# A change to a kernel

A Trainium2 kernel in Tile for eight cores. Each change is traced through the code before it is run; then its result is given, and at the end why.

## The inputs

From the reference program:

~~~python
D_MODEL = 1024
BATCH = 1
SEQ = 1024
DEPTH = 1
D_MIX = 2 * D_MODEL
D_SSM = D_MIX // 2
SSM_HEAD_DIM = 64
SSM_HEADS = D_SSM // SSM_HEAD_DIM
SSM_GROUPS = 2
SSM_HEADS_PER_GROUP = SSM_HEADS // SSM_GROUPS
D_STATE = 128
D_CONV = 5
CHUNK = 128
D_XBC = D_SSM + 2 * SSM_GROUPS * D_STATE
D_ATTN = D_MIX - D_SSM
ATTN_HEADS = 8
ATTN_HEAD_DIM = D_ATTN // ATTN_HEADS // 2
ATTN_V_DIM = 2 * ATTN_HEAD_DIM
Q_BLOCK = 128
D_IN_PROJ = D_SSM + D_XBC + 2 * SSM_HEADS + 4 * D_ATTN
ALPHA = (2.0 * DEPTH) ** 0.25
BETA = (8.0 * DEPTH) ** -0.25
LN_EPS = 1e-5
RMS_EPS = 1e-5
kernel_name = "hybrid_ssd_diffattn_deepnorm_encoder"
_first_inputs = setup_float32
_narrow_inputs = setup_float32
~~~

The reference program's inputs, by name, type and shape, before any split over the cores:

~~~text
x: bfloat16 [1, 1024, 1024]
ln_emb_g: bfloat16 [1024]
ln_emb_b: bfloat16 [1024]
w_in: bfloat16 [1, 1024, 6688]
conv_w: bfloat16 [1, 5, 1536]
conv_b: bfloat16 [1, 1536]
A_log_fwd: bfloat16 [1, 16]
A_log_bwd: bfloat16 [1, 16]
dt_bias_fwd: bfloat16 [1, 16]
dt_bias_bwd: bfloat16 [1, 16]
D_skip: bfloat16 [1, 16]
ssm_norm_g: bfloat16 [1, 1024]
lambda_q1: bfloat16 [1, 64]
lambda_k1: bfloat16 [1, 64]
lambda_q2: bfloat16 [1, 64]
lambda_k2: bfloat16 [1, 64]
subln_g: bfloat16 [1, 128]
w_out: bfloat16 [1, 2048, 1024]
ln_g: bfloat16 [1, 1024]
ln_b: bfloat16 [1, 1024]
~~~

## The kernel

This version passes the check below.

~~~python
import numpy as np
import ml_dtypes
import concourse.bass as bass
from concourse import mybir
AF = mybir.ActivationFunctionType
ALU = mybir.AluOpType
AX = mybir.AxisListType
BF = mybir.dt.bfloat16
F32 = mybir.dt.float32
ALLC = ("core_a", "core_b", "hbm")
GROUPS = [list(range(8))]
ALPHA = 2.0 ** 0.25
EPS = 1e-5
LAM_INIT = 0.8 - 0.6
GUARD = 3600.0
def input_shard_spec():
    return {
        "x": (None, ALLC, None),
        "A_log_fwd": (None, ALLC),
        "A_log_bwd": (None, ALLC),
        "dt_bias_fwd": (None, ALLC),
        "dt_bias_bwd": (None, ALLC),
        "D_skip": (None, ALLC),
    }
def _const_tables():
    pos = np.arange(1024)
    blk, off = pos // 128, pos % 128
    qrow = np.zeros((64, 1024), np.float32)
    for i in range(8):
        ind = (blk == i).astype(np.float32)
        qrow[i] = ind
        qrow[8 + i] = ind
        qrow[16 + i] = ind * off
    krow = np.zeros((8, 64, 1024), np.float32)
    dtile = np.zeros((8, 128, 128), np.float32)
    ar = np.arange(128)
    for h in range(8):
        slope = 2.0 ** -(h + 1)
        for i in range(8):
            s = np.sign(i - blk).astype(np.float32)
            krow[h, i] = -slope * s * 128 * (i - blk)
            krow[h, 8 + i] = slope * s * off
            krow[h, 16 + i] = -slope * s
        krow[h, 32:40] = 1.0
        dtile[h] = -slope * np.abs(ar[:, None] - ar[None, :])
    up = (ar[:, None] <= ar[None, :]).astype(np.float32)
    lo = (ar[:, None] >= ar[None, :]).astype(np.float32)
    misc = np.concatenate([np.eye(128, dtype=np.float32), up, lo, ((ar[:, None] % 32) == np.arange(8)[None, :]).astype(np.float32)], axis=1)
    b = ml_dtypes.bfloat16
    return qrow.astype(b), krow.astype(b), dtile.astype(b), misc.astype(b), np.concatenate([np.eye(128, dtype=np.float32), up, lo, np.ones((128, 128), np.float32)], axis=1)
def kernel(tc, ins, outs):
    nc = tc.nc
    out = outs[0]
    qrow_n, krow_n, dtile_n, misc_n, miscf_n = _const_tables()
    qrow_d = nc.inline_tensor(qrow_n, name="c_qrow")
    krow_d = nc.inline_tensor(krow_n, name="c_krow")
    dtile_d = nc.inline_tensor(dtile_n, name="c_dtile")
    misc_d = nc.inline_tensor(misc_n, name="c_misc")
    miscf_d = nc.inline_tensor(miscf_n, name="c_miscf")
    scr = nc.dram_tensor("scr_rows", [32, 128], F32)
    x, w_in, w_out = ins["x"], ins["w_in"], ins["w_out"]
    pid = nc.sync.partition_id()
    grp = pid // 4
    vpid = nc.vector.partition_id()
    import contextlib
    with contextlib.ExitStack() as st:
        pool = st.enter_context(tc.sbuf_pool(name="sb", bufs=1))
        wk = st.enter_context(tc.sbuf_pool(name="wk", bufs=2))
        pa = st.enter_context(tc.psum_pool(name="pa", bufs=2))
        pb = st.enter_context(tc.psum_pool(name="pb", bufs=4))
        st.enter_context(nc.allow_non_contiguous_dma(reason="column slices"))
        st.enter_context(nc.allow_low_precision(reason="bf16 kernel"))
        SHARE = {"res": "xt", "xt": "xt", "E": "g8b", "sq2": "pT0", "us": "g2", "R0": "ga4", "R1": "ga5","R2":"ga6","R3":"ga7", "fin": "hT", "hw": "g4a", "H0": "g4a", "H1": "wxs", "wbc": "g4b", "wqk": "g4c", "xe": "g4b", "usq": "g4c",
                 "bca": "g8", "rows": "g8", "dg": "g4d", "cbm": "g4d", "wtm": "g6", "yt": "g6", "xp": "g2", "u": "g2", "uT": "hTr0", "xsT": "g2c", "yT": "g2c"}
        def T(name, shape, dt=BF):
            return pool.tile(shape, dt, name=name, tag=SHARE.get(name, name))
        def PA(dt=F32):
            return pa.tile([128, 1024], dt, name="psa", tag="A")
        def PB(shape, dt=F32):
            return pb.tile(shape, dt, name="psb", tag="B")
        ms = tc.manual_schedule()
        st.enter_context(ms)
        xt = T("xt", [128, 1024])
        nc.sync.dma_start(out=xt[:], in_=x[0, :, :])
        smr = T("smr", [64, 128])
        nc.scalar.dma_start(out=smr[0:8, :], in_=ins["ln_emb_g"][:].rearrange("(k p) -> k p", p=128))
        nc.scalar.dma_start(out=smr[8:16, :], in_=ins["ln_emb_b"][:].rearrange("(k p) -> k p", p=128))
        cmisc = T("cmisc", [128, 392])
        nc.scalar.dma_start(out=cmisc[:], in_=misc_d[:, :])
        ident, upm, lom = cmisc[:, 0:128], cmisc[:, 128:256], cmisc[:, 256:384]
        bmask = cmisc[:, 384:392]
        smc = T("smc", [32, 128])
        def wslice(col, n=128):
            return w_in[0, :, bass.ds(col, n)].rearrange("(k p) c -> p k c", p=128)
        wxs = T("wxs", [128, 8, 128])
        nc.sync.dma_start(out=wxs[:], in_=wslice(1024 + 128 * pid))
        wbc = T("wbc", [128, 8, 256])
        nc.sync.dma_start(out=wbc[:, :, 0:128], in_=wslice(2048 + 128 * grp))
        nc.sync.dma_start(out=wbc[:, :, 128:256], in_=wslice(2304 + 128 * grp))
        for j, col in enumerate((128 * pid, 1024 + 128 * grp, 1280 + 128 * grp)):
            nc.sync.dma_start(out=smc[5 * j:5 * j + 5, :], in_=ins["conv_w"][0, :, bass.ds(col, 128)])
            nc.sync.dma_start(out=smc[15 + j:16 + j, :], in_=ins["conv_b"][0:1, bass.ds(col, 128)])
        neghalf = T("neghalf", [128, 8], F32)
        nc.gpsimd.memset(neghalf[:], -0.5)
        hT = T("hT", [128, 10, 8, 128])
        nc.gpsimd.memset(hT[:, 0], 0.0)
        nc.gpsimd.memset(hT[:, 9], 0.0)
        va = T("va", [128, 8, 130])
        nc.gpsimd.memset(va[:, :, 128:130], 1.0)
        oq = T("oq", [128, 4])
        nc.gpsimd.memset(oq[:], 0.0)
        nc.gpsimd.memset(oq[:, 0:1], 1.0)
        nc.gpsimd.memset(oq[:, 3:4], 1.0)
        mx32 = T("mx32", [32, 32], F32)
        nc.gpsimd.memset(mx32[:], 0.0)
        xp = T("xp", [128, 1028])
        nc.gpsimd.memset(xp[:, 0:2], 0.0)
        nc.gpsimd.memset(xp[:, 1026:1028], 0.0)
        def rsqrt(dst, src, n, scale):
            tmp = wk.tile([128, n], F32, name="rs_t%d" % n)
            nc.vector.tensor_scalar(tmp[:], src, scale, EPS, op0=ALU.mult, op1=ALU.add)
            nc.gpsimd.tensor_tensor(dst, tmp[:], neghalf[:, 0:n], op=ALU.pow)
        st1 = T("st1", [128, 2, 6], F32)
        mv1 = T("mv1", [128, 2], F32)
        rs1 = T("rs1", [128, 1], F32)
        for i in range(2):
            nc.vector.bn_stats(st1[:, i, :], xt[:, i * 512:(i + 1) * 512])
        nc.vector.bn_aggr(mv1[:], st1[:].rearrange("p a b -> p (a b)"))
        rsqrt(rs1[:], mv1[:, 1:2], 1, 1.0)
        pwm = PA()
        for i in range(10):
            nc.tensor.matmul(pwm[:, 0:512], lhsT=hT[:, 0, 0, :], rhs=hT[:, 0, 0:4, :], start=True, stop=True)
        pgb = PB([128, 64], BF)
        nc.tensor.transpose(pgb[:, 0:16], smr[0:16, :], ident[0:16, 0:16])
        gb = T("gb", [128, 16], F32)
        nc.vector.tensor_copy(gb[:], pgb[:, 0:16])
        xn = T("xn", [128, 1024])
        hTr = [T("hTr%d" % q, [128, 4, 128]) for q in range(2)]
        ptx = [PB([128, 512], BF) for q in range(2)]
        for s in range(2):
            nc.vector.tensor_scalar(xn[:, s * 512:(s + 1) * 512], xt[:, s * 512:(s + 1) * 512], mv1[:, 0:1], rs1[:], op0=ALU.subtract, op1=ALU.mult)
            for k in range(4):
                nc.tensor.transpose(ptx[s][:, k * 128:(k + 1) * 128], xn[:, (4 * s + k) * 128:(4 * s + k + 1) * 128], ident)
        for k in range(4):
            nc.vector.tensor_scalar(hTr[0][:, k, :], ptx[0][:, k * 128:(k + 1) * 128], gb[:, k:k + 1], gb[:, 8 + k:9 + k], op0=ALU.mult, op1=ALU.add)
            nc.scalar.activation(hTr[1][:, k, :], ptx[1][:, k * 128:(k + 1) * 128], AF.Identity, bias=gb[:, 12 + k:13 + k], scale=gb[:, 4 + k:5 + k])
        NCH = 4
        ch = [hT[:, 1:9, 2 * s:2 * s + 2, :].rearrange("p r k t -> p r (k t)") for s in range(NCH)]
        with tc.collective(replica_groups=GROUPS, shared_outs=list(ch), sems=NCH) as cc:
            for s in range(NCH):
                n = cc.remote_dma_broadcast_einops(ch[s], hTr[s // 2][:, 2 * (s % 2):2 * (s % 2) + 2, :].rearrange("p k t -> p (k t)"), remote_sem=cc.sems[s], repeat="R p f -> S p R f")
                cc.wait_inc(cc.sems[s], n, acquire=[ch[s]])
        psm = PB([128, 64], BF)
        nc.tensor.transpose(psm[:, 0:18], smc[0:18, :], ident[0:18, 0:18])
        cwc = T("cwc", [128, 18], F32)
        nc.vector.tensor_copy(cwc[:], psm[:, 0:18])
        wqk = T("wqk", [128, 8, 256])
        wtm = T("wtm", [128, 8, 384])
        wdt = T("wdt", [128, 8, 32])
        nc.gpsimd.tensor_copy(wdt[0:1, 0, 0:1], hT[0:1, 1, 0, 0:1])
        dg = T("dg", [128, 3, 5, 128])
        for j in (0, 1, 2):
            for k in range(5):
                nc.gpsimd.tensor_scalar(dg[:, j, k, :], ident, cwc[:, 5 * j + k:5 * j + k + 1], 1.0, op0=ALU.mult, op1=ALU.mult)
        nc.sync.dma_start(out=wdt[:], in_=w_in[0, :, 2560:2592].rearrange("(k p) c -> p k c", p=128))
        par = T("par", [128, 10])
        for j, n in enumerate(("A_log_fwd", "A_log_bwd", "dt_bias_fwd", "dt_bias_bwd", "D_skip")):
            nc.sync.dma_start(out=par[:, 2 * j:2 * j + 2], in_=ins[n][0:1, :].to_broadcast([128, 2]))
        nc.sync.dma_start(out=wqk[:, :, 0:128], in_=wslice(2592 + 128 * pid))
        cmf = T("cmf", [128, 512], F32)
        nc.sync.dma_start(out=cmf[:], in_=miscf_d[:, :])
        identf, upf, lof, onesf = (cmf[:, i * 128:(i + 1) * 128] for i in range(4))
        nc.sync.dma_start(out=wqk[:, :, 128:256], in_=wslice(3616 + 128 * pid))
        nc.sync.dma_start(out=wtm[:, :, 0:128], in_=wslice(5664 + 128 * pid))
        nc.sync.dma_start(out=wtm[:, :, 128:256], in_=wslice(0 + 128 * pid))
        nc.sync.dma_start(out=wtm[:, :, 256:384], in_=wslice(4640 + 128 * pid))
        qa = [T("qa0", [128, 1024]), T("qa1", [128, 1024])]
        ka = [T("ka0", [128, 1024]), T("ka1", [128, 1024])]
        def hrhs(k, half):
            return hT[:, 1 + 4 * half:5 + 4 * half, k, :]
        psx = PA()
        for s in range(4):
            for half in range(2):
                for k in range(2 * s, 2 * s + 2):
                    nc.tensor.matmul(psx[:, half * 512:(half + 1) * 512], lhsT=wxs[:, k, :], rhs=hrhs(k, half), start=(k == 0), stop=(k == 7))
        w4 = vpid % 4
        hw = T("hw", [128, 8, 260])
        for s in range(2):
            ks = slice(4 * s, 4 * s + 4)
            for a in range(2):
                nc.vector.tensor_copy(hw[:, ks, 2 + a * 128:130 + a * 128], hT[:, bass.ds(2 * w4 + 1 + a, 1), ks, :].rearrange("p r k t -> p (r k) t"))
            nc.vector.tensor_copy(hw[:, ks, 0:2], hT[:, bass.ds(2 * w4, 1), ks, 126:128].rearrange("p r k t -> p (r k) t"))
            nc.vector.tensor_copy(hw[:, ks, 258:260], hT[:, bass.ds(2 * w4 + 3, 1), ks, 0:2].rearrange("p r k t -> p (r k) t"))
        nc.scalar.copy(xp[:, 2:514], psx[:, 0:512])
        nc.scalar.copy(xp[:, 514:1026], psx[:, 512:1024])
        wd4 = T("wd4", [128, 8, 4])
        nc.vector.tensor_copy(wd4[:].rearrange("p k (d h) -> p k d h", d=2),
                              wdt[:].rearrange("p k (d h) -> p k d h", d=2)[:, :, :, bass.ds(2 * vpid, 2)])
        psd = PB([128, 512])
        psdv = psd[:, 0:32].rearrange("p (t j) -> p t j", j=4)
        for t in range(8):
            for k in range(8):
                nc.tensor.matmul(psdv[:, t, :], lhsT=hT[:, 1 + t, k, :], rhs=wd4[:, k, :], start=(k == 0), stop=(k == 7))
        nc.scalar.preload_act_table_set("natural_log_exp_and_others")
        dtx = T("dtx", [128, 4, 8], F32)
        nc.vector.tensor_tensor(dtx[:], psd[:, 0:32].rearrange("p (t j) -> p j t", j=4), par[:, 4:8].unsqueeze(2).to_broadcast([128, 4, 8]), op=ALU.add)
        dta_ = T("dtabs", [128, 32], F32)
        dtxf = dtx[:].rearrange("p a b -> p (a b)")
        nc.vector.scalar_tensor_tensor(dta_[:], in0=dtxf, scalar=-1.0, in1=dtxf, op0=ALU.mult, op1=ALU.max)
        aneg = T("aneg", [128, 4], F32)
        nc.scalar.activation(aneg[:], par[:, 0:4], AF.Exp)
        nc.vector.tensor_scalar(aneg[:], aneg[:], -1.0, None, op0=ALU.mult)
        bcp = T("bcp", [128, 2, 260])
        for j in range(2):
            ps = PB([128, 260])
            for k in range(8):
                nc.tensor.matmul(ps[:], lhsT=wbc[:, k, j * 128:(j + 1) * 128], rhs=hw[:, k, :], start=(k == 0), stop=(k == 7))
            nc.vector.tensor_copy(bcp[:, j, :], ps[:])
        bco = T("bco", [128, 2, 256])
        bca = T("bca", [128, 8, 512])
        bcT = T("bcT", [128, 4, 2, 256])
        vgrp = vpid // 4
        def BT(c):
            return bcT[:, c // 2, 0, (c % 2) * 128:(c % 2) * 128 + 128]
        def CT(c):
            return bcT[:, c // 2, 1, (c % 2) * 128:(c % 2) * 128 + 128]
        xtm = T("xtm", [128, 8, 128])
        btm = T("btm", [128, 8, 128])
        cbm = T("cbm", [128, 2, 8, 128])
        xsT = T("xsT", [128, 1024])
        def bconv(j):
            ps = PB([128, 256])
            for k in range(5):
                nc.tensor.matmul(ps[:], lhsT=dg[:, 1 + j, k, :], rhs=bcp[:, j, k:k + 256], start=(k == 0), stop=(k == 4))
            nc.scalar.activation(bco[:, j, :], ps[:], AF.Silu, bias=cwc[:, 16 + j:17 + j])
        psxc = PA()
        def xconv_mm(half):
            for k in range(5):
                nc.tensor.matmul(psxc[:, half * 512:(half + 1) * 512], lhsT=dg[:, 0, k, :], rhs=xp[:, k + half * 512:k + half * 512 + 512], start=(k == 0), stop=(k == 4))
        def xconv_act():
            nc.scalar.activation(xsT[:], psxc[:], AF.Silu, bias=cwc[:, 15:16])
        def proj_half(ps, j, half, k0=0, k1=8):
            for k in range(k0, k1):
                nc.tensor.matmul(ps[:, half * 512:(half + 1) * 512], lhsT=wqk[:, k, j * 128:(j + 1) * 128], rhs=hrhs(k, half), start=(k == 0), stop=(k == 7))
        nc.scalar.activation(dta_[:], dta_[:], AF.Exp, scale=-1.0)
        nc.scalar.activation(dta_[:], dta_[:], AF.Ln, bias=1.0)
        dt = T("dt", [128, 4, 8], F32)
        dtf = dt[:].rearrange("p a b -> p (a b)")
        nc.vector.scalar_tensor_tensor(dtf, in0=dtxf, scalar=0.0, in1=dta_[:], op0=ALU.max, op1=ALU.add)
        dtA = T("dtA", [128, 4, 8], F32)
        nc.vector.tensor_tensor(dtA[:], dt[:], aneg[:].unsqueeze(2).to_broadcast([128, 4, 8]), op=ALU.mult)
        dtAf = dtA[:].rearrange("p a b -> p (a b)")
        lnd = T("lnd", [128, 32], F32)
        nc.vector.tensor_scalar(lnd[:], dtf, 1e-30, None, op0=ALU.max)
        nc.scalar.activation(lnd[:], lnd[:], AF.Ln)
        xconv_mm(0)
        ps = PB([128, 64])
        nc.tensor.matmul(ps[:, 0:16], lhsT=upf, rhs=dtAf[:, 0:16], start=True, stop=True)
        nc.tensor.matmul(ps[:, 16:32], lhsT=lof, rhs=dtAf[:, 16:32], start=True, stop=True)
        nc.tensor.matmul(ps[:, 32:64], lhsT=onesf, rhs=dtAf, start=True, stop=True)
        cs = T("cs", [128, 64], F32)
        nc.vector.tensor_copy(cs[:], ps[:])
        xconv_mm(1)
        csT = PB([32, 128])
        nc.tensor.transpose(csT[:], cs[:, 0:32], identf)
        csr = T("csr", [32, 128], F32)
        nc.vector.tensor_copy(csr[:], csT[:])
        nc.sync.dma_start(out=scr[:, :], in_=csr[:])
        al = T("al", [128, 32], F32)
        nc.vector.tensor_tensor(al[:], cs[:, 0:32], lnd[:], op=ALU.subtract)
        tmp32 = T("tmp32", [128, 32], F32)
        nc.vector.tensor_tensor(tmp32[:], cs[:, 32:64], al[:], op=ALU.subtract)
        ee = T("ee", [128, 96], F32)
        nc.scalar.activation(ee[:, 64:96], tmp32[:], AF.Exp)
        nc.scalar.activation(ee[:, 0:64], cs[:], AF.Exp)
        ee3 = ee[:].rearrange("p (a c) -> p a c", c=8)
        nc.scalar.preload_act_table_set("silu_and_others")
        bconv(0)
        bconv(1)
        with tc.collective(replica_groups=GROUPS, shared_outs=[bca[:]], sems=1) as cc:
            (r,) = cc.sems
            n = cc.remote_dma_broadcast_einops(bca[:], bco[:].rearrange("p a b -> p (a b)"), remote_sem=r, repeat="R p f -> S p R f")
            cc.wait_inc(r, n, acquire=[bca[:]])
        xconv_act()
        nc.scalar.preload_act_table_set("exp_and_others")
        R = [T("R%d" % j, [128, 8, 128], F32) for j in range(4)]
        scf = scr[:, :].rearrange("a b -> (a b)").unsqueeze(0)
        for j in range(4):
            nc.sync.dma_start(out=R[j][:].rearrange("p a b -> p (a b)"), in_=scf[:, j * 1024:(j + 1) * 1024].to_broadcast([128, 1024]))
        nc.sync.dma_start(out=qa[0][64:128, :], in_=qrow_d[:, :])
        nc.sync.dma_start(out=qa[1][0:64, :], in_=qrow_d[:, :])
        kr = krow_d[bass.ds(pid, 1), :, :].rearrange("a p c -> (a p) c")
        nc.sync.dma_start(out=ka[0][64:128, :], in_=kr)
        nc.sync.dma_start(out=ka[1][0:64, :], in_=kr)
        dtile = T("dtile", [128, 128])
        nc.sync.dma_start(out=dtile[:], in_=dtile_d[bass.ds(pid, 1), :, :].rearrange("a p c -> (a p) c"))
        lqk = T("lqk", [128, 4, 64])
        for j, n in enumerate(("lambda_q1", "lambda_k1", "lambda_q2", "lambda_k2")):
            nc.sync.dma_start(out=lqk[:, j, :], in_=ins[n][0:1, :].to_broadcast([128, 64]))
        smg = T("smg", [16, 128])
        nc.sync.dma_start(out=smg[0:8, :], in_=ins["ssm_norm_g"][0, :].rearrange("(k p) -> k p", p=128))
        nc.sync.dma_start(out=smg[8:9, :], in_=ins["subln_g"][0:1, :])
        rows = T("rows", [128, 4, 1024])
        for j, n in enumerate(("ln_emb_g", "ln_emb_b")):
            nc.sync.dma_start(out=rows[:, j, :], in_=ins[n][:].unsqueeze(0).to_broadcast([128, 1024]))
        for j, n in enumerate(("ln_g", "ln_b")):
            nc.sync.dma_start(out=rows[:, 2 + j, :], in_=ins[n][0:1, :].to_broadcast([128, 1024]))
        wo = T("wo", [128, 16, 1024])
        for j in range(4):
            nc.sync.dma_start(out=wo[:, 4 * j:4 * j + 4, :], in_=w_out[0, 512 * j:512 * (j + 1), :].rearrange("(k p) c -> p k c", p=128))
        def EX(j4):
            for j in range(8):
                jj = 8 * j4 + j
                nc.vector.tensor_scalar(R[j4][:, j, :], R[j4][:, j, :], al[:, jj:jj + 1], lnd[:, jj:jj + 1], op0=ALU.subtract, op1=ALU.min)
        E = T("E", [128, 32, 128])
        def EE(j4):
            nc.scalar.activation(E[:, 8 * j4:8 * j4 + 8, :], R[j4][:], AF.Exp)
        EX(0)
        psq = PA()
        proj_half(psq, 0, 0)
        proj_half(psq, 0, 1)
        ps = PB([128, 1024], BF)
        for c in range(8):
            nc.tensor.transpose(ps[:, c * 128:(c + 1) * 128], xsT[:, c * 128:(c + 1) * 128], ident)
        nc.vector.tensor_copy(xtm[:].rearrange("p c f -> p (c f)"), ps[:])
        xe = T("xe", [128, 8, 2, 128])
        x4 = xtm[:].rearrange("p c (h q) -> p c h q", h=2)
        for d in range(2):
            for h in range(2):
                s2 = ee3[:, 8 + 2 * d + h, :].unsqueeze(2).to_broadcast([128, 8, 64])
                nc.gpsimd.tensor_tensor(xe[:, :, d, h * 64:(h + 1) * 64], x4[:, :, h, :], s2, op=ALU.mult)
        xD = T("xD", [128, 8, 128])
        for h in range(2):
            nc.gpsimd.tensor_tensor(xD[:, :, h * 64:(h + 1) * 64], x4[:, :, h, :], par[:, 8 + h:9 + h].unsqueeze(2).to_broadcast([128, 8, 64]), op=ALU.mult)
        sq2 = T("sq2", [128, 2, 1024])
        sqq, sqk = sq2[:, 0, :], sq2[:, 1, :]
        nc.scalar.mul(qa[0][0:64, :], psq[0:64, :], 0.125)
        nc.scalar.mul(qa[1][64:128, :], psq[64:128, :], 0.125)
        nc.scalar.activation(sqq, psq[:], AF.Square, scale=0.125)
        nc.vector.tensor_copy(bcT[:].rearrange("p w a t -> p w (a t)"), bca[:, bass.ds(4 * vgrp, 4), :])
        EX(1)
        psk = PA()
        proj_half(psk, 1, 0)
        proj_half(psk, 1, 1)
        nc.scalar.activation(sqk, psk[:], AF.Square)
        nc.scalar.copy(ka[1][64:128, :], psk[64:128, :])
        nc.scalar.copy(ka[0][0:64, :], psk[0:64, :])
        def EM(j4):
            nc.vector.tensor_tensor(E[:, 8 * j4:8 * j4 + 8, :], E[:, 8 * j4:8 * j4 + 8, :], cbm[:, j4 // 2], op=ALU.mult)
        H = [T("H%d" % d, [128, 8, 128]) for d in range(2)]
        nc.gpsimd.memset(H[0][:, 0, :], 0.0)
        nc.gpsimd.memset(H[1][:, 7, :], 0.0)
        stps = [T("ss%d" % q, [128, 2, 256]) for q in range(4)]
        def ST(q):
            ps = PB([128, 2, 256])
            for c in range(2):
                nc.tensor.matmul(ps[:, c, :], lhsT=btm[:, 2 * q + c, :], rhs=xe[:, 2 * q + c, :, :].rearrange("p d f -> p (d f)"), start=True, stop=True)
            nc.scalar.copy(stps[q][:], ps[:])
        def HREC(k, d):
            src = (k - 1) if d == 0 else (8 - k)
            dst = k if d == 0 else (7 - k)
            eng = nc.vector
            for h in range(2):
                eng.scalar_tensor_tensor(
                    H[d][:, dst, h * 64:(h + 1) * 64], in0=H[d][:, src, h * 64:(h + 1) * 64],
                    scalar=ee3[:, 4 + 2 * d + h, src:src + 1],
                    in1=stps[src // 2][:, src % 2, d * 128 + h * 64:d * 128 + (h + 1) * 64], op0=ALU.mult, op1=ALU.add)
        gz = T("gz", [128, 8, 256])
        nlam = T("nlam", [128, 1], F32)
        fl = T("fl", [1, 1], mybir.dt.int32)
        mt = T("mt", [32, 32], F32)
        pst_ = {}
        zh_ = [T("zh%d" % i, [128, 256]) for i in range(2)]
        def TM(t):
            ps = PB([128, 384])
            for k in range(8):
                nc.tensor.matmul(ps[:], lhsT=hT[:, 1 + t, k, :], rhs=wtm[:, k, :], start=(k == 0), stop=(k == 7))
            pst_[t] = ps
        def TME(t):
            ps = pst_[t]
            nc.scalar.activation(gz[:, t, :], ps[:, 0:256], AF.Tanh, scale=0.5)
            zh = zh_[t % 2]
            nc.scalar.mul(zh[:], ps[:, 0:256], 0.5)
            nc.gpsimd.tensor_tensor(gz[:, t, :], gz[:, t, :], zh[:], op=ALU.mult)
            nc.gpsimd.tensor_tensor(gz[:, t, :], gz[:, t, :], zh[:], op=ALU.add)
            nc.vector.tensor_copy(va[:, t, 0:128], ps[:, 256:384])
        EE(0)
        TM(0)
        EX(2)
        TME(0)
        EE(1)
        TM(1)
        TME(1)
        psn = PA()
        for half in range(2):
            hs = slice(half * 512, (half + 1) * 512)
            nc.tensor.matmul(psn[0:2, hs], lhsT=oq[:, 0:2], rhs=sqq[:, hs], start=True, stop=False)
            nc.tensor.matmul(psn[0:2, hs], lhsT=oq[:, 2:4], rhs=sqk[:, hs], start=False, stop=True)
        ps = PB([128, 1024], BF)
        for c in range(8):
            nc.tensor.transpose(ps[:, c * 128:(c + 1) * 128], BT(c), ident)
        nc.vector.tensor_copy(btm[:].rearrange("p c f -> p (c f)"), ps[:])
        TM(2)
        TME(2)
        nc.vector.tensor_reduce(mx32[0:2, 0:1], psn[0:2, :], axis=AX.X, op=ALU.max)
        nc.vector.transpose(mt[:], mx32[:])
        nc.vector.tensor_scalar(fl[:], mt[0:1, 0:1], mt[0:1, 1:2], GUARD, op0=ALU.mult, op1=ALU.is_gt)
        ST(0)
        ST(3)
        TM(3)
        TME(3)
        HREC(1, 0)
        HREC(1, 1)
        ST(1)
        ST(2)
        for q in range(2):
            ps = PB([128, 4, 128])
            for c in range(4):
                nc.tensor.matmul(ps[:, c, :], lhsT=BT(4 * q + c), rhs=CT(4 * q + c), start=True, stop=True)
            for d, m in enumerate((upm, lom)):
                nc.vector.tensor_tensor(cbm[:, d, 4 * q:4 * q + 4, :], ps[:], m.unsqueeze(1).to_broadcast([128, 4, 128]), op=ALU.mult)
        TM(4)
        TME(4)
        HREC(2, 0)
        HREC(2, 1)
        HREC(3, 0)
        HREC(3, 1)
        EX(3)
        EE(2)
        TM(5)
        TME(5)
        HREC(4, 0)
        HREC(4, 1)
        TM(6)
        TME(6)
        EE(3)
        HREC(5, 0)
        HREC(5, 1)
        TM(7)
        TME(7)
        rv = nc.values_load(fl[0:1, 0:1], engines=[mybir.EngineType.PE, mybir.EngineType.DVE], min_val=0, max_val=1, skip_runtime_bounds_check_because="flag is 0 or 1")
        mxc = T("mxc", [128, 128], F32)
        mrow = T("mrow", [128, 128])
        with tc.If(rv > 0):
            nc.vector.memset(mxc[:], 0.0)
            for r_, base in ((0, 96), (1, 32)):
                for i in range(8):
                    ps = PA()
                    for half in range(2):
                        nc.tensor.matmul(ps[:, half * 512:(half + 1) * 512], lhsT=qa[r_][:, i * 128:(i + 1) * 128], rhs=ka[r_][:, half * 512:(half + 1) * 512], start=True, stop=True)
                    nc.tensor.matmul(ps[:, i * 128:(i + 1) * 128], lhsT=ident, rhs=dtile[:], start=False, stop=True, skip_group_check=True)
                    nc.vector.tensor_reduce(mxc[:, base + i:base + i + 1], ps[:], axis=AX.X, op=ALU.max)
            ps = PB([128, 128])
            nc.tensor.transpose(ps[:], mxc[:], identf)
            nc.vector.tensor_scalar(mrow[:], ps[:], -1.0, None, op0=ALU.mult)
            for r_, base in ((0, 96), (1, 32)):
                nc.vector.tensor_tensor(qa[r_][base:base + 8, :].rearrange("p (b t) -> p b t", b=8),
                                        mrow[base:base + 8, :].unsqueeze(1).to_broadcast([8, 8, 128]),
                                        bmask[base:base + 8, :].unsqueeze(2).to_broadcast([8, 8, 128]), op=ALU.mult)
        pT = [T("pT%d" % h_, [128, 8, 2, 512]) for h_ in range(2)]
        def S(half, J):
            ps = PA()
            for r_ in range(2):
                o_ = ps[:, r_ * 512:(r_ + 1) * 512]
                nc.tensor.matmul(o_, lhsT=ka[r_][:, J * 128:(J + 1) * 128], rhs=qa[r_][:, half * 512:(half + 1) * 512], start=True, stop=True)
                if J // 4 == half:
                    jj = J % 4
                    nc.tensor.matmul(ps[:, r_ * 512 + jj * 128:r_ * 512 + (jj + 1) * 128], lhsT=ident, rhs=dtile[:], start=False, stop=True, skip_group_check=True)
            nc.scalar.activation(pT[half][:, J, :, :].rearrange("p a b -> p (a b)"), ps[:], AF.Exp)
        o_all = T("o_all", [128, 8, 128])
        ssq = T("ssq", [128, 8], F32)
        rs_o = T("rs_o", [128, 8], F32)
        ya = T("ya", [128, 8, 128])
        av_ = {}
        def AVM(i, r_):
            half, ii = i // 4, i % 4
            if r_ == 0:
                av_[i] = PB([128, 2, 256])
            ps = av_[i]
            for J in range(8):
                nc.tensor.matmul(ps[:, r_, 0:129], lhsT=pT[half][:, J, r_, ii * 128:(ii + 1) * 128], rhs=va[:, J, 0:129], start=(J == 0), stop=(J == 7))
        def AV(i):
            AVM(i, 0)
            AVM(i, 1)
            AVE(i)
        def AVE(i):
            ps = av_[i]
            rr = wk.tile([128, 2], F32, name="rr")
            nc.vector.reciprocal(rr[:], ps[:, :, 128])
            t1 = wk.tile([128, 128], F32, name="t1")
            if True:
                nc.vector.tensor_scalar(t1[:], ps[:, 1, 0:128], rr[:, 1:2], nlam[:], op0=ALU.mult, op1=ALU.mult)
            nc.vector.scalar_tensor_tensor(o_all[:, i, :], in0=ps[:, 0, 0:128], scalar=rr[:, 0:1], in1=t1[:], op0=ALU.mult, op1=ALU.add)
            sq = wk.tile([128, 128], BF, name="sq")
            nc.scalar.activation(sq[:], o_all[:, i, :], AF.Square, accum_out=ssq[:, i:i + 1])
        epsc = T("epsc", [128, 1], F32)
        nc.gpsimd.memset(epsc[:], EPS)
        def arsqrt(dst, src, scale):
            nc.scalar.activation(dst, src, AF.Ln, bias=epsc[:], scale=scale)
            nc.scalar.activation(dst, dst, AF.Exp, scale=-0.5)
        def YA(i0, i1):
            arsqrt(rs_o[:, i0:i1], ssq[:, i0:i1], 1.0 / 128)
            for i in range(i0, i1):
                nc.vector.scalar_tensor_tensor(ya[:, i, :], in0=o_all[:, i, :], scalar=rs_o[:, i:i + 1], in1=gz[:, i, 0:128], op0=ALU.mult, op1=ALU.mult)
        yt = T("yt", [128, 8, 2, 128])
        def YOFF(q):
            ps = PB([128, 2, 4, 64])
            for c in range(2):
                cc_ = 2 * q + c
                for d in range(2):
                    nc.tensor.matmul(ps[:, c, 2 * d:2 * d + 2, :].rearrange("p a b -> p (a b)"), lhsT=CT(cc_), rhs=H[d][:, cc_, :], start=True, stop=True)
            for c in range(2):
                cc_ = 2 * q + c
                nc.vector.tensor_tensor(yt[:, cc_, :, :].rearrange("p d (h f) -> p (d h) f", h=2), ps[:, c, :, :],
                                        ee3[:, 0:4, cc_].unsqueeze(2).to_broadcast([128, 4, 64]), op=ALU.mult)
        u = T("u", [128, 8, 128])
        def YD(q):
            ps = PB([128, 4, 128])
            sl = slice(4 * q, 4 * q + 4)
            nc.tensor.matmul(ps[:].rearrange("p c f -> p (c f)"), lhsT=ident, rhs=xD[:, sl, :].rearrange("p c f -> p (c f)"), start=True, stop=False, skip_group_check=True)
            for c in range(4):
                cc_ = 4 * q + c
                for d in range(2):
                    for h in range(2):
                        nc.tensor.matmul(ps[:, c, h * 64:(h + 1) * 64], lhsT=E[:, (2 * d + h) * 8 + cc_, :], rhs=xtm[:, cc_, h * 64:(h + 1) * 64], start=False, stop=False, skip_group_check=True)
            for d in range(2):
                nc.tensor.matmul(ps[:], lhsT=ident, rhs=yt[:, sl, d, :], start=False, stop=(d == 1), skip_group_check=True)
            nc.vector.tensor_tensor(u[:, sl, :], ps[:], gz[:, sl, 128:256], op=ALU.mult)
        hres = T("hres", [128, 1024], F32)
        nc.gpsimd.tensor_tensor(hres[:], xn[:], rows[:, 0, :], op=ALU.mult)
        nc.gpsimd.tensor_tensor(hres[:], hres[:], rows[:, 1, :], op=ALU.add)
        nc.gpsimd.tensor_scalar(hres[:], hres[:], ALPHA, 1.0, op0=ALU.mult, op1=ALU.mult)
        for k in range(6, 8):
            HREC(k, 0)
            HREC(k, 1)
        EM(0)
        S(0, 0)
        S(0, 1)
        YOFF(0)
        EM(1)
        S(0, 2)
        YOFF(1)
        EM(2)
        S(0, 3)
        YOFF(2)
        EM(3)
        S(0, 4)
        YOFF(3)
        S(0, 5)
        YD(0)
        S(0, 6)
        YD(1)
        lm = T("lm", [128, 2, 64], F32)
        nc.vector.tensor_tensor(lm[:], lqk[:, 0:4:2, :], lqk[:, 1:4:2, :], op=ALU.mult)
        lsum = T("lsum", [128, 2], F32)
        nc.vector.tensor_reduce(lsum[:], lm[:], axis=AX.X, op=ALU.add)
        nc.scalar.activation(lsum[:], lsum[:], AF.Exp)
        nc.vector.tensor_tensor(nlam[:], lsum[:, 1:2], lsum[:, 0:1], op=ALU.subtract)
        nc.vector.tensor_scalar(nlam[:], nlam[:], -LAM_INIT, None, op0=ALU.add)
        pst = PB([128, 1024], BF)
        for c in range(8):
            nc.tensor.transpose(pst[:, c * 128:(c + 1) * 128], u[:, c, :], ident)
        uT = T("uT", [128, 8, 128])
        nc.vector.tensor_copy(uT[:].rearrange("p c f -> p (c f)"), pst[:])
        uR = T("uR", [128, 8, 128])
        with tc.collective(replica_groups=GROUPS, shared_outs=[uR[:]], sems=1) as cc:
            (r,) = cc.sems
            n = cc.remote_dma_broadcast_einops(uR[:], uT[:], remote_sem=r, rearrange="R p S f -> S p R f")
            cc.wait_inc(r, n, acquire=[uR[:]])
        psg = PB([128, 16], BF)
        nc.tensor.transpose(psg[:, 0:9], smg[0:9, :], ident[0:9, 0:9])
        gsf = T("gsf", [128, 9], F32)
        nc.vector.tensor_copy(gsf[:], psg[:, 0:9])
        nc.vector.tensor_scalar(gsf[:, 8:9], gsf[:, 8:9], 1.0 - LAM_INIT, None, op0=ALU.mult)
        usq = T("usq", [128, 8, 128])
        us = T("us", [128, 8, 128])
        S(0, 7)
        nc.gpsimd.tensor_tensor(usq[:], uR[:], uR[:], op=ALU.mult)
        for j in range(8):
            nc.gpsimd.tensor_scalar(us[:, j, :], uR[:, j, :], gsf[:, j:j + 1], 1.0, op0=ALU.mult, op1=ALU.mult)
        for J in range(8):
            S(1, J)
            AVM(J // 2, J % 2)
            if J % 2:
                AVE(J // 2)
        psr = PB([128, 2])
        for g in range(2):
            for j in range(4):
                nc.tensor.matmul(psr[:, g:g + 1], lhsT=usq[:, 4 * g + j, :], rhs=va[:, 0, 128:129], start=(j == 0), stop=(j == 3))
        nc.scalar.preload_act_table_set("natural_log_exp_and_others")
        rs_u = T("rs_u", [128, 2], F32)
        arsqrt(rs_u[:], psr[:], 1.0 / 512)
        AV(4)
        YA(0, 4)
        AV(5)
        AV(6)
        AV(7)
        YA(4, 8)
        def SSMOUT(g):
            ps = PA()
            for hf in range(2):
                for j in range(4):
                    nc.tensor.matmul(ps[:, hf * 512:(hf + 1) * 512], lhsT=us[:, 4 * g + j, :], rhs=wo[:, 4 * g + j, hf * 512:(hf + 1) * 512], start=(j == 0), stop=(j == 3))
            return ps
        pg0 = SSMOUT(0)
        psy = PB([128, 1024], BF)
        for c in range(8):
            nc.tensor.transpose(psy[:, c * 128:(c + 1) * 128], ya[:, c, :], ident)
        yT = T("yT", [128, 8, 128])
        nc.vector.tensor_scalar(yT[:].rearrange("p c f -> p (c f)"), psy[:], gsf[:, 8:9], None, op0=ALU.mult)
        yR = T("yR", [128, 8, 128])
        with tc.collective(replica_groups=GROUPS, shared_outs=[yR[:]], sems=1) as cc:
            (r,) = cc.sems
            n = cc.remote_dma_broadcast_einops(yR[:], yT[:], remote_sem=r, rearrange="R p S f -> S p R f")
            cc.wait_inc(r, n, acquire=[yR[:]])
        pg1 = SSMOUT(1)
        for g, ps in ((0, pg0), (1, pg1)):
            nc.vector.scalar_tensor_tensor(hres[:], in0=ps[:], scalar=rs_u[:, g:g + 1], in1=hres[:], op0=ALU.mult, op1=ALU.add)
        ps = PA()
        st2 = T("st2", [128, 2, 6], F32)
        for hf in range(2):
            for j in range(8):
                nc.tensor.matmul(ps[:, hf * 512:(hf + 1) * 512], lhsT=yR[:, j, :], rhs=wo[:, 8 + j, hf * 512:(hf + 1) * 512], start=(j == 0), stop=(j == 7))
            nc.vector.tensor_tensor(hres[:, hf * 512:(hf + 1) * 512], ps[:, hf * 512:(hf + 1) * 512], hres[:, hf * 512:(hf + 1) * 512], op=ALU.add)
            nc.vector.bn_stats(st2[:, hf, :], hres[:, hf * 512:(hf + 1) * 512])
        mv2 = T("mv2", [128, 2], F32)
        rs2 = T("rs2", [128, 1], F32)
        nc.vector.bn_aggr(mv2[:], st2[:].rearrange("p a b -> p (a b)"))
        arsqrt(rs2[:], mv2[:, 1:2], 1.0)
        nc.vector.scalar_tensor_tensor(hres[:], in0=hres[:], scalar=mv2[:, 0:1], in1=rows[:, 2, :], op0=ALU.subtract, op1=ALU.mult)
        res = T("res", [128, 1024])
        nc.vector.scalar_tensor_tensor(res[:], in0=hres[:], scalar=rs2[:], in1=rows[:, 3, :], op0=ALU.mult, op1=ALU.add)
        fin = T("fin", [128, 8, 1024])
        with tc.collective(replica_groups=GROUPS, shared_outs=[fin[:]], sems=1) as cc:
            (r,) = cc.sems
            n = cc.remote_dma_broadcast_einops(fin[:], res[:], remote_sem=r, repeat="R p f -> S p R f")
            cc.wait_inc(r, n, acquire=[fin[:]])
        orr = out[0, :, :].rearrange("(t p) d -> p t d", p=128)
        for t in range(4):
            (nc.sync if t % 2 == 0 else nc.scalar).dma_start(out=orr[:, 2 * t:2 * t + 2, :], in_=fin[:, 2 * t:2 * t + 2, :])
~~~

## The check

Each version is built for the chip and then run in the instruction-level simulator with its race detector on. The run must end, and the outputs must be finite and agree with the reference within bounds. A version can fail by a data race, a semaphore race, a deadlock, NaN or inf, wrong values, a read of memory that it has not written, or a refusal by the build. The simulator fills memory that was never written with NaN and refuses most reads of bytes that still belong to an earlier tile. Tile gives a tile its slot at its first write; tiles of one tag take their slots in the order in which the code first writes them, while other ready work may be reordered; a deadlock over slots is found when the kernel is built.

## Change 1, to the kernel above

~~~diff
--- before.py
+++ after.py
@@ -2,6 +2,7 @@
 import ml_dtypes
 import concourse.bass as bass
 from concourse import mybir
+from concourse.libnrt import PhysicalAddress, get_dma_mask_from_physical, logical_to_physical_core_id
 AF = mybir.ActivationFunctionType
 ALU = mybir.AluOpType
 AX = mybir.AxisListType
@@ -70,7 +71,7 @@
         pb = st.enter_context(tc.psum_pool(name="pb", bufs=4))
         st.enter_context(nc.allow_non_contiguous_dma(reason="column slices"))
         st.enter_context(nc.allow_low_precision(reason="bf16 kernel"))
-        SHARE = {"res": "xt", "xt": "xt", "E": "g8b", "sq2": "pT0", "us": "g2", "R0": "ga4", "R1": "ga5","R2":"ga6","R3":"ga7", "fin": "hT", "hw": "g4a", "H0": "g4a", "H1": "wxs", "wbc": "g4b", "wqk": "g4c", "xe": "g4b", "usq": "g4c",
+        SHARE = {"res0": "xt", "xt": "xt", "E": "g8b", "sq2": "pT0", "us": "g2", "R0": "ga4", "R1": "ga5","R2":"ga6","R3":"ga7", "fin0": "hT", "fin1": "pT0", "hw": "g4a", "H0": "g4a", "H1": "wxs", "wbc": "g4b", "wqk": "g4c", "xe": "g4b", "usq": "g4c",
                  "bca": "g8", "rows": "g8", "dg": "g4d", "cbm": "g4d", "wtm": "g6", "yt": "g6", "xp": "g2", "u": "g2", "uT": "hTr0", "xsT": "g2c", "yT": "g2c"}
         def T(name, shape, dt=BF):
             return pool.tile(shape, dt, name=name, tag=SHARE.get(name, name))
@@ -386,25 +387,25 @@
             nc.vector.tensor_copy(va[:, t, 0:128], ps[:, 256:384])
         EE(0)
         TM(0)
-        EX(2)
         TME(0)
-        EE(1)
-        TM(1)
-        TME(1)
         psn = PA()
         for half in range(2):
             hs = slice(half * 512, (half + 1) * 512)
             nc.tensor.matmul(psn[0:2, hs], lhsT=oq[:, 0:2], rhs=sqq[:, hs], start=True, stop=False)
             nc.tensor.matmul(psn[0:2, hs], lhsT=oq[:, 2:4], rhs=sqk[:, hs], start=False, stop=True)
+        nc.vector.tensor_reduce(mx32[0:2, 0:1], psn[0:2, :], axis=AX.X, op=ALU.max)
+        nc.vector.transpose(mt[:], mx32[:])
+        nc.vector.tensor_scalar(fl[:], mt[0:1, 0:1], mt[0:1, 1:2], GUARD, op0=ALU.mult, op1=ALU.is_gt)
+        EE(1)
+        TM(1)
+        TME(1)
         ps = PB([128, 1024], BF)
         for c in range(8):
             nc.tensor.transpose(ps[:, c * 128:(c + 1) * 128], BT(c), ident)
         nc.vector.tensor_copy(btm[:].rearrange("p c f -> p (c f)"), ps[:])
         TM(2)
         TME(2)
-        nc.vector.tensor_reduce(mx32[0:2, 0:1], psn[0:2, :], axis=AX.X, op=ALU.max)
-        nc.vector.transpose(mt[:], mx32[:])
-        nc.vector.tensor_scalar(fl[:], mt[0:1, 0:1], mt[0:1, 1:2], GUARD, op0=ALU.mult, op1=ALU.is_gt)
+        EX(2)
         ST(0)
         ST(3)
         TM(3)
@@ -413,31 +414,6 @@
         HREC(1, 1)
         ST(1)
         ST(2)
-        for q in range(2):
-            ps = PB([128, 4, 128])
-            for c in range(4):
-                nc.tensor.matmul(ps[:, c, :], lhsT=BT(4 * q + c), rhs=CT(4 * q + c), start=True, stop=True)
-            for d, m in enumerate((upm, lom)):
-                nc.vector.tensor_tensor(cbm[:, d, 4 * q:4 * q + 4, :], ps[:], m.unsqueeze(1).to_broadcast([128, 4, 128]), op=ALU.mult)
-        TM(4)
-        TME(4)
-        HREC(2, 0)
-        HREC(2, 1)
-        HREC(3, 0)
-        HREC(3, 1)
-        EX(3)
-        EE(2)
-        TM(5)
-        TME(5)
-        HREC(4, 0)
-        HREC(4, 1)
-        TM(6)
-        TME(6)
-        EE(3)
-        HREC(5, 0)
-        HREC(5, 1)
-        TM(7)
-        TME(7)
         rv = nc.values_load(fl[0:1, 0:1], engines=[mybir.EngineType.PE, mybir.EngineType.DVE], min_val=0, max_val=1, skip_runtime_bounds_check_because="flag is 0 or 1")
         mxc = T("mxc", [128, 128], F32)
         mrow = T("mrow", [128, 128])
@@ -457,6 +433,31 @@
                 nc.vector.tensor_tensor(qa[r_][base:base + 8, :].rearrange("p (b t) -> p b t", b=8),
                                         mrow[base:base + 8, :].unsqueeze(1).to_broadcast([8, 8, 128]),
                                         bmask[base:base + 8, :].unsqueeze(2).to_broadcast([8, 8, 128]), op=ALU.mult)
+        for q in range(2):
+            ps = PB([128, 4, 128])
+            for c in range(4):
+                nc.tensor.matmul(ps[:, c, :], lhsT=BT(4 * q + c), rhs=CT(4 * q + c), start=True, stop=True)
+            for d, m in enumerate((upm, lom)):
+                nc.vector.tensor_tensor(cbm[:, d, 4 * q:4 * q + 4, :], ps[:], m.unsqueeze(1).to_broadcast([128, 4, 128]), op=ALU.mult)
+        TM(4)
+        TME(4)
+        HREC(2, 0)
+        HREC(2, 1)
+        HREC(3, 0)
+        HREC(3, 1)
+        EE(2)
+        EX(3)
+        TM(5)
+        TME(5)
+        HREC(4, 0)
+        HREC(4, 1)
+        TM(6)
+        TME(6)
+        HREC(5, 0)
+        HREC(5, 1)
+        EE(3)
+        TM(7)
+        TME(7)
         pT = [T("pT%d" % h_, [128, 8, 2, 512]) for h_ in range(2)]
         def S(half, J):
             ps = PA()
@@ -499,7 +500,6 @@
             nc.scalar.activation(dst, src, AF.Ln, bias=epsc[:], scale=scale)
             nc.scalar.activation(dst, dst, AF.Exp, scale=-0.5)
         def YA(i0, i1):
-            arsqrt(rs_o[:, i0:i1], ssq[:, i0:i1], 1.0 / 128)
             for i in range(i0, i1):
                 nc.vector.scalar_tensor_tensor(ya[:, i, :], in0=o_all[:, i, :], scalar=rs_o[:, i:i + 1], in1=gz[:, i, 0:128], op0=ALU.mult, op1=ALU.mult)
         yt = T("yt", [128, 8, 2, 128])
@@ -590,12 +590,23 @@
         nc.scalar.preload_act_table_set("natural_log_exp_and_others")
         rs_u = T("rs_u", [128, 2], F32)
         arsqrt(rs_u[:], psr[:], 1.0 / 512)
+        arsqrt(rs_o[:, 0:4], ssq[:, 0:4], 1.0 / 128)
+        psy = [PB([128, 512], BF) for q in range(2)]
+        yT = T("yT", [128, 8, 128])
         AV(4)
+        AVM(5, 0)
+        AVM(5, 1)
         YA(0, 4)
-        AV(5)
+        AVE(5)
         AV(6)
+        for c in range(4):
+            nc.tensor.transpose(psy[0][:, c * 128:(c + 1) * 128], ya[:, c, :], ident)
+        arsqrt(rs_o[:, 4:6], ssq[:, 4:6], 1.0 / 128)
         AV(7)
-        YA(4, 8)
+        nc.vector.tensor_scalar(yT[:, 0:4, :].rearrange("p c f -> p (c f)"), psy[0][:], gsf[:, 8:9], None, op0=ALU.mult)
+        YA(4, 6)
+        arsqrt(rs_o[:, 6:8], ssq[:, 6:8], 1.0 / 128)
+        YA(6, 8)
         def SSMOUT(g):
             ps = PA()
             for hf in range(2):
@@ -603,11 +614,9 @@
                     nc.tensor.matmul(ps[:, hf * 512:(hf + 1) * 512], lhsT=us[:, 4 * g + j, :], rhs=wo[:, 4 * g + j, hf * 512:(hf + 1) * 512], start=(j == 0), stop=(j == 3))
             return ps
         pg0 = SSMOUT(0)
-        psy = PB([128, 1024], BF)
-        for c in range(8):
-            nc.tensor.transpose(psy[:, c * 128:(c + 1) * 128], ya[:, c, :], ident)
-        yT = T("yT", [128, 8, 128])
-        nc.vector.tensor_scalar(yT[:].rearrange("p c f -> p (c f)"), psy[:], gsf[:, 8:9], None, op0=ALU.mult)
+        for c in range(4, 8):
+            nc.tensor.transpose(psy[1][:, (c - 4) * 128:(c - 3) * 128], ya[:, c, :], ident)
+        nc.vector.tensor_scalar(yT[:, 4:8, :].rearrange("p c f -> p (c f)"), psy[1][:], gsf[:, 8:9], None, op0=ALU.mult)
         yR = T("yR", [128, 8, 128])
         with tc.collective(replica_groups=GROUPS, shared_outs=[yR[:]], sems=1) as cc:
             (r,) = cc.sems
@@ -627,14 +636,32 @@
         rs2 = T("rs2", [128, 1], F32)
         nc.vector.bn_aggr(mv2[:], st2[:].rearrange("p a b -> p (a b)"))
         arsqrt(rs2[:], mv2[:, 1:2], 1.0)
-        nc.vector.scalar_tensor_tensor(hres[:], in0=hres[:], scalar=mv2[:, 0:1], in1=rows[:, 2, :], op0=ALU.subtract, op1=ALU.mult)
-        res = T("res", [128, 1024])
-        nc.vector.scalar_tensor_tensor(res[:], in0=hres[:], scalar=rs2[:], in1=rows[:, 3, :], op0=ALU.mult, op1=ALU.add)
-        fin = T("fin", [128, 8, 1024])
-        with tc.collective(replica_groups=GROUPS, shared_outs=[fin[:]], sems=1) as cc:
-            (r,) = cc.sems
-            n = cc.remote_dma_broadcast_einops(fin[:], res[:], remote_sem=r, repeat="R p f -> S p R f")
-            cc.wait_inc(r, n, acquire=[fin[:]])
+        res = [T("res%d" % h, [128, 512]) for h in range(2)]
+        fin = [T("fin%d" % h, [128, 8, 512]) for h in range(2)]
+        nb = T("nb", [128, 1], F32)
+        g2, b2 = rows[:, 2, :], rows[:, 3, :]
+        nc.vector.scalar_tensor_tensor(hres[:, 0:512], in0=hres[:, 0:512], scalar=mv2[:, 0:1], in1=g2[:, 0:512], op0=ALU.subtract, op1=ALU.mult)
+        nc.vector.scalar_tensor_tensor(nb[:], in0=mv2[:, 0:1], scalar=-1.0, in1=rs2[:], op0=ALU.mult, op1=ALU.mult)
+        nc.scalar.activation(res[1][:], hres[:, 512:1024], AF.Identity, bias=nb[:], scale=rs2[:])
+        nc.vector.scalar_tensor_tensor(res[0][:], in0=hres[:, 0:512], scalar=rs2[:], in1=b2[:, 0:512], op0=ALU.mult, op1=ALU.add)
+        nc.vector.tensor_tensor(res[1][:], res[1][:], g2[:, 512:1024], op=ALU.mult)
+        nc.vector.tensor_tensor(res[1][:], res[1][:], b2[:, 512:1024], op=ALU.add)
+        with tc.collective(replica_groups=GROUPS, shared_outs=[fin[0][:], fin[1][:]], sems=2) as cc:
+            for arm in tc.SwitchCoreId([mybir.EngineType.Pool], n=128):
+                rank = arm.logical % 8
+                dst = logical_to_physical_core_id(arm.logical - rank, arm.node_id_4, trn_type="TRN2")
+                pad = PhysicalAddress.from_phys(dst, node_id=arm.node_id_4)
+                mask = get_dma_mask_from_physical(int(arm) % 128, dst)
+                for h in range(2):
+                    cc.remote_dma(fin[h][:, rank, :], res[h][:], remote_sem=cc.sems[h], pid=pad.pnc, routing_id=pad.rid, dma_engine_mask=mask)
+                if rank == 0:
+                    for h in range(2):
+                        tot = 0
+                        for r in range(8):
+                            src = logical_to_physical_core_id(arm.logical + r, arm.node_id_4, trn_type="TRN2")
+                            tot += get_dma_mask_from_physical(src, dst).bit_count()
+                        cc.wait_inc(cc.sems[h], tot, acquire=[fin[h][:]])
         orr = out[0, :, :].rearrange("(t p) d -> p t d", p=128)
-        for t in range(4):
-            (nc.sync if t % 2 == 0 else nc.scalar).dma_start(out=orr[:, 2 * t:2 * t + 2, :], in_=fin[:, 2 * t:2 * t + 2, :])
+        for h in range(2):
+            for t in range(2):
+                (nc.sync if t == 0 else nc.scalar).dma_start(out=orr[:, 4 * t:4 * t + 4, 512 * h:512 * (h + 1)], in_=fin[h][:, 4 * t:4 * t + 4, :])
~~~

### Trace

1. The diff, in order.
   - An import of core-id helpers.
   - SHARE: `res0` takes tag xt, `fin0` takes hT, `fin1` takes pT0; `res1` and `nb` get tags of their own.
   - The psn, mx32 and fl work moves up; EX(2) moves down.
   - The If moves above the cbm, TM(4..7) and HREC(2..5) block; EX(3)/EE(2) and the EE(3) position swap.
   - arsqrt leaves YA and is called for columns 0:4, 4:6 and 6:8; psy becomes two PB tiles; yT is written in halves.
   - The last normalisation is split in two. The broadcast into fin becomes `cc.remote_dma` inside `tc.SwitchCoreId`. The output DMAs are split by column half.

2. Space. The new bytes are res1, 512 * 2 = 1024, and nb, padded to 32.
   - Running sums of the tags, with small tiles padded to 32 bytes: through cmf 56736; through ee 91744; through R0..R3 108128; through wo 141920; through pT0 168544; through pT1 195104; through hres 204992; through rs2 about 209856.
   - With the new tiles the total is about 210912, against about 208 KiB. About 2 KiB remains, so it fits on this count.
   - fin0 and fin1 need 8 * 512 * 2 = 8192 bytes each; slot hT has 20480 and pT0 has 16384.

3. Is fl computed from complete data after the move? psn reads sqq and sqk, both written by ACT earlier in the code. The reduce reads psn[0:2], then mx32 is transposed into mt, and fl is written before `values_load`. mx32 was zeroed by memset. The order holds by data dependence.

4. Does the earlier If catch a PSUM tile open, or an unwritten operand?
   - Before it the PB tiles are TM(0..3), the btm transpose and ST(0,3,1,2), each with its copies out written before the If.
   - In PA, psq, psk and psn have all been read.
   - qa, ka and dtile have their DMAs and copies earlier. The row change to qa still precedes S.
   - Inside are PE and DVE instructions only, the two engines given to `values_load`. No cycle appears.

5. EX and EE order: EX(2) now stands after TME(2), and EE(2) follows after the If. EX(3) precedes EE(3), and both precede EM(3). cbm is written after the If and read first by EM(0). cbm takes g4d after the last reader of dg (bconv and xconv), all earlier. Nothing reads ahead of its writer.

6. The psy slots, with 4 PB buffers: first writes run psr, av4, av5, av6, psy[0], av7, psy[1].
   - psy[0] can take psr's slot after arsqrt(rs_u) on ACT has read it.
   - av7 can take av4's slot after AVE(4), which precedes YA(0,4) on DVE.
   - psy[1] takes av5's slot after AVE(5).
   - The transposes into psy[0] need ya[0..3], which need rs_o[0:4], from ssq[0:4] alone. No wait points back at a later tile.

7. The rs_o columns: arsqrt 0:4 stands after AVE(3), 4:6 after AVE(6) and 6:8 after AVE(7). YA(4,6) and YA(6,8) follow their own columns. psy[1] holds c = 4..7 at offsets 0..384; yT[:, 0:4] and yT[:, 4:8] together cover 8 * 128. Complete.

8. Arithmetic of the last norm: half 0 is (h - mean) * g * rs + b. Half 1 is h * rs + nb with nb = -mean * rs, then times g, then plus b. These agree; half 1 has two more bf16 roundings, which is small. hres[:, 512:1024] is not overwritten by the half-0 instruction. The scale and bias are [128,1] operands, which the Trainium skill's ScalarE page allows.

9. The collective.
   - The earlier form was `repeat="R p f -> S p R f"`: every core got all eight rows.
   - The new target is `dst = logical_to_physical_core_id(arm.logical - rank, ...)`. For logical 0, rank 0, dst is core 0. For logical 3, rank 3, dst is core 3 - 3 = 0. For logical 7, dst is 0. In the next group, logical 8 has rank 0 and dst 8.
   - Each core therefore sends one copy per half, into `fin[h][:, rank, :]` of the group's core 0. No line sends to cores 1..7.

10. The wait on core 0: `tot` adds the mask bit counts of eight sources per half. The sender passes the mask for its own core and the same dst, so the counts look consistent. Each half has its own semaphore, so one half cannot fill the other's count. fin1 in pT0 follows AV(0..3), the last readers of that slot; fin0 in hT follows TM(7). Both are named in shared_outs. On core 0 the gather appears sound.

11. Do cores 1..7 read fin? The last loop has no rank condition: `dma_start(out=orr[...], in_=fin[h][:, 4 * t:4 * t + 4, :])` runs on every core.
    - On core 3, `wait_inc` stands under `if rank == 0`, so that arm has no wait.
    - Core 3's own remote_dma writes core 0's fin, not its own, and no peer names core 3 as dst.
    - Core 3 therefore reads 8192 bytes per half that no one wrote under the name fin. The bytes under fin0 were last written as hT (the gathered activations), and those under fin1 as pT0 (the exponentials).

12. Might the check take only core 0's output? The printed lines do not say which cores are compared. The refusal to read bytes still owned by an earlier tile, however, does not depend on the comparison: the DMA on cores 1..7 makes that read. If shared_outs alone counts as a write there, the read could go unnoticed. Nothing printed shows that, and the declaration moves no bytes.

13. Weighing. The reordering, the PSUM slots, the space and the norm arithmetic all close. What remains is the output DMA on cores 1..7, which reads fin0 and fin1 without any writer on every schedule. It would be met as a read of another tile's bytes; if unnoticed, wrong output on those cores would come second, and a pass is possible only if the check overlooks both. The forecast is a refused read of stale tile data, with real doubt over how the check treats the cores outside rank 0.

Verdict before the run: it reads memory that it has not written, or goes out of bounds (chance of passing: 42 in 100).

### Result

The version read memory that it had not written, or went out of bounds.

~~~text
concourse.bass_interp.WorkerFailure: Worker process crashed during simulation: 2 (exit code 1), 3 (exit code 1), 4 (exit code 1), 6 (exit code 1), 7 (exit code 1), 8 (exit code 1)
Worker 2 raised RuntimeError: Attempt to read data for sbuf tensor fin0_1354 (id: 134) accessed memory that's potentially conflicting with
- hT_133 (line 77, id: 13)
(The other workers' errors are in this exception's `raised`, and on stderr.)
~~~

## Trying a fix

Step 11 found it: fin0_1354 is fin[0], hT_133 the earlier owner of tag hT, and worker 2 one of six whose store reads it unfilled. Unguarded stores need all eight rows on every core, as before the change; a broadcast per half supplies them and keeps the split.

~~~diff
--- before.py
+++ after.py
@@ -648,18 +648,7 @@
         nc.vector.tensor_tensor(res[1][:], res[1][:], b2[:, 512:1024], op=ALU.add)
         with tc.collective(replica_groups=GROUPS, shared_outs=[fin[0][:], fin[1][:]], sems=2) as cc:
-            for arm in tc.SwitchCoreId([mybir.EngineType.Pool], n=128):
-                rank = arm.logical % 8
-                dst = logical_to_physical_core_id(arm.logical - rank, arm.node_id_4, trn_type="TRN2")
-                pad = PhysicalAddress.from_phys(dst, node_id=arm.node_id_4)
-                mask = get_dma_mask_from_physical(int(arm) % 128, dst)
-                for h in range(2):
-                    cc.remote_dma(fin[h][:, rank, :], res[h][:], remote_sem=cc.sems[h], pid=pad.pnc, routing_id=pad.rid, dma_engine_mask=mask)
-                if rank == 0:
-                    for h in range(2):
-                        tot = 0
-                        for r in range(8):
-                            src = logical_to_physical_core_id(arm.logical + r, arm.node_id_4, trn_type="TRN2")
-                            tot += get_dma_mask_from_physical(src, dst).bit_count()
-                        cc.wait_inc(cc.sems[h], tot, acquire=[fin[h][:]])
+            for h in range(2):
+                n = cc.remote_dma_broadcast_einops(fin[h][:], res[h][:], remote_sem=cc.sems[h], repeat="R p f -> S p R f")
+                cc.wait_inc(cc.sems[h], n, acquire=[fin[h][:]])
         orr = out[0, :, :].rearrange("(t p) d -> p t d", p=128)
         for h in range(2):
~~~

Every core now receives eight rows of 512 columns in both fin tiles, and each store waits for its own half's count. The first collective already has several semaphores with one broadcast each, so the form is known. Space and tags stay unchanged. The remaining risk is a second fault in the reordered middle or in the extra bf16 roundings of half 1, which the crash could have hidden; both traced clean. Chance of passing: 88 in 100.

The patched version passed the check.

The pass confirms that the broadcasts fill `fin[0]` and `fin[1]` for every core's stores; the patched version was not run on a chip. The patch cures the fault and keeps the two halves, but gives up the gather to the rank-0 core. A rank condition on the output loop is another place to mend; it would serve only if no other core's `out` is needed. "one of six whose store reads it unfilled" is wrong: seven cores per group store unfilled tiles, and only worker 2's error is printed.

## Why change 1 failed

The deciding rule, a refused read of an earlier tile's bytes, comes from the stated check and the message. Before the change, `repeat="R p f -> S p R f"` wrote `fin` on every core, and `cc.wait_inc(r, n, acquire=[fin[:]])` stood under no rank condition.

A read after the arms join waits for the largest count that any arm announced, and the join makes up the difference on the other arms. So the stores outside rank 0 neither hang nor wait for data. By the code, the seven cores would store stale `hT` and `pT0` bytes into `out`.

The trace in hindsight. The forecast was right. Steps 9 and 11 decided it: all targets are the rank-0 core, and the output loop has no rank condition. The result settles step 12's doubt whether `shared_outs` counts as a write for the simulator's refusal: it does not. Whether the check compares the outputs of the other cores stays open, since the patched version fills `fin` on all of them.

Step 11's "reads 8192 bytes per half" holds only per partition, the unit of step 2: one partition row of fin[h] is 8 * 512 * 2 = 8192 bytes, and over 128 partitions a half is 1 MiB.

Step 2's sums were not needed, and the built version ran. The reordering and the norm in two halves passed together in the patched version. Step 10's mask counts rest on helpers whose bodies are not printed, and the patched version no longer uses them.

To carry over. When a broadcast becomes a gather to one core, list every later read of the destination on the other cores, and check that each either runs only on the receiving core or reads bytes that some other write puts there.
